# A change to a kernel

A Trainium2 kernel in raw Bass. Each change is traced through the code before it is run; then its result is given, and at the end why.

## The inputs

From the reference program:

~~~python
D_MODEL = 1024
BATCH = 1
SEQ = 512
DEPTH = 1
HEAD_DIM = 64
ATTN_GROUPS = ((128, 1), (512, 4), (2048, 16))
HEADS_PER_GROUP = 4
N_ATTN_HEADS = HEADS_PER_GROUP * len(ATTN_GROUPS)
ATTN_WIDTH = N_ATTN_HEADS * HEAD_DIM
BLK = 128
ROPE_THETA = 10000.0
SGU_CHUNK = 128
SGU_GROUPS = 12
SGU_GROUP_DIM = 64
SGU_WIDTH = SGU_GROUPS * SGU_GROUP_DIM
IN_WIDTH = 3 * ATTN_WIDTH + 2 * SGU_WIDTH + 2 * D_MODEL
SPLITS = (ATTN_WIDTH, 2 * ATTN_WIDTH, 3 * ATTN_WIDTH, 3 * ATTN_WIDTH + 2 * SGU_WIDTH, 3 * ATTN_WIDTH + 2 * SGU_WIDTH + D_MODEL)
N_EXPERTS = 32
TOP_K = 4
D_EXPERT = D_MODEL
SWIGLU_LIMIT = 7.0
SWIGLU_ALPHA = 1.702
MOE_BLOCK = 128
EPS = 1e-6
NEG_INF = -1e30
kernel_name = "hybrid_dilated_attn_sgu_moe"
_drawn_inputs = setup_inputs
def setup_inputs(seed: int = 0) -> dict:
    key = jax.random.key(seed)
    ks = jax.random.split(key, 20)
    f32 = jnp.float32
    nrm = lambda k, shape, scale: jax.random.normal(k, shape, f32) * scale
    x = jax.random.normal(ks[0], (BATCH, SEQ, D_MODEL), f32)
    offset = jax.random.randint(ks[1], (BATCH, 1), 0, 1024, dtype=jnp.int32)
    positions = offset + jnp.arange(SEQ, dtype=jnp.int32)[None, :]
    return {
        "x": x,
        "positions": positions,
        "norm1_g": 1.0 + nrm(ks[2], (DEPTH, D_MODEL), 0.02),
        "w_in": nrm(ks[3], (DEPTH, D_MODEL, IN_WIDTH), D_MODEL ** -0.5),
        "q_norm_g": 1.0 + nrm(ks[4], (DEPTH, HEAD_DIM), 0.02),
        "k_norm_g": 1.0 + nrm(ks[5], (DEPTH, HEAD_DIM), 0.02),
        "sgu_ln_g": 1.0 + nrm(ks[6], (DEPTH, SGU_WIDTH), 0.02),
        "sgu_ln_b": nrm(ks[7], (DEPTH, SGU_WIDTH), 0.02),
        "w_spatial": nrm(ks[8], (DEPTH, SGU_GROUPS, SGU_CHUNK, SGU_CHUNK), SGU_CHUNK ** -0.5),
        "b_spatial": 1.0 + nrm(ks[9], (DEPTH, SGU_GROUPS, SGU_CHUNK), 0.1),
        "w_branch_a": nrm(ks[10], (DEPTH, ATTN_WIDTH, D_MODEL), ATTN_WIDTH ** -0.5),
        "w_branch_b": nrm(ks[11], (DEPTH, SGU_WIDTH, D_MODEL), SGU_WIDTH ** -0.5),
        "w_out": nrm(ks[12], (DEPTH, D_MODEL, D_MODEL), D_MODEL ** -0.5),
        "norm2_g": 1.0 + nrm(ks[13], (DEPTH, D_MODEL), 0.02),
        "w_router": nrm(ks[14], (DEPTH, D_MODEL, N_EXPERTS), D_MODEL ** -0.5),
        "b_router": nrm(ks[15], (DEPTH, N_EXPERTS), 0.01),
        "w_gate_up": nrm(ks[16], (DEPTH, N_EXPERTS, D_MODEL, 2 * D_EXPERT), D_MODEL ** -0.5),
        "b_gate_up": nrm(ks[17], (DEPTH, N_EXPERTS, 2 * D_EXPERT), 0.01),
        "w_down": nrm(ks[18], (DEPTH, N_EXPERTS, D_EXPERT, D_MODEL), D_EXPERT ** -0.5),
        "b_down": nrm(ks[19], (DEPTH, N_EXPERTS, D_MODEL), 0.01),
    }
def setup_inputs(seed=0):
    import zlib
    import numpy as np
    out = dict(_drawn_inputs(seed))
    spreads = {}
    factors = {'q_norm_g': 5.157, 'k_norm_g': 7.281, 'b_gate_up': 8.0, 'b_down': 8.0, 'sgu_ln_b': 3.037}
    for name, (base, spread) in spreads.items():
        noise = np.random.default_rng([zlib.crc32(name.encode()), seed]).standard_normal(out[name].shape)
        drawn = base * np.exp(spread * noise) if base else spread * noise
        out[name] = __import__('jax').numpy.asarray(drawn.astype(out[name].dtype))
    for name, factor in factors.items():
        out[name] = (out[name] * factor).astype(out[name].dtype)
    return out
~~~

## The kernel

This version passes the check below. Parts that the changes do not touch are left out, as marked.

~~~python
from contextlib import ExitStack
import numpy as np
import concourse.bass as bass
from concourse import mybir
P = 128
F32 = mybir.dt.float32
F32R = mybir.dt.float32r
I32 = mybir.dt.int32
U32 = mybir.dt.uint32
ALU = mybir.AluOpType
ACT = mybir.ActivationFunctionType
AX_X = mybir.AxisListType.X
WIDTHS = (64, 96, 128)
# ... lines 14 to 30 left out
    def __init__(self, eng, sem, before=0):
        self.eng, self.sem, self.before, self.n = eng, sem, before, 0
# ... lines 33 to 36 left out
def hybrid_layer(nc, x, positions, norm1_g, w_in, q_norm_g, k_norm_g, sgu_ln_g, sgu_ln_b, w_spatial,
                 b_spatial, w_branch_a, w_branch_b, w_out, norm2_g, w_router, b_router, w_gate_up,
                 b_gate_up, w_down, b_down, out):
    _, T, D = x.shape
    TT = T // P
    KD = D // P
    HD = q_norm_g.shape[1]
    HALF = HD // 2
    AW = w_branch_a.shape[1]
    KA = AW // P
    HEADS = AW // HD
    GROUPS = 3
    HPG = HEADS // GROUPS
    GW = HPG * HD
    SG = w_spatial.shape[1]
    SW = SG * HD
# ... lines 53 to 56 left out
    CW = 256
    PAIRS = D // CW
# ... lines 59 to 61 left out
    SCALE = float(HD) ** -0.5
    LIMIT, ALPHA = 7.0, 1.702
    COL_V = 3 * AW + SW
    COL_U = 3 * AW
    COL_GA = 3 * AW + 2 * SW
    COL_GB = COL_GA + D
# ... lines 68 to 70 left out
    with ExitStack() as ctx:
        def sb(name, shape, dt=F32):
            return ctx.enter_context(nc.sbuf_tensor(name, shape, dt))
        def sem(name):
            return ctx.enter_context(nc.semaphore(name))
        SLOT = 2 * F
        WORK = 20480
        with ExitStack() as parts:
            def part(name, tiles, width):
                return parts.enter_context(nc.sbuf_tensor(name, [P, tiles, width], F32R))
            merged_high = part("merged_high", KD, T)
            buf_h1 = part("buf_h1", KD, CW)
            attn_high = part("attn_high", KA, T)
            buf_h2 = part("buf_h2", KD, CW)
            buf_h3 = part("buf_h3", KD, CW)
            sgu_high = part("sgu_high", KA, T)
            buf_s = [part(f"buf_s{s}", KD, CW) for s in range(4)]
            h_high = part("h_high", KD, T)
            h_low = part("h_low", KD, T)
            merged_low = part("merged_low", KD, T)
            buf_h0 = part("buf_h0", KD, CW)
            attn_low = part("attn_low", KA, T)
            sgu_low = part("sgu_low", KA, T)
        ring = sb("ring", [P, RING, SLOT])
        flat = ring[:, :, :].rearrange("p s n -> p (s n)")
        qk = flat[:, 0:2 * TT * AW].rearrange("p (k t n) -> p k t n", k=2, t=TT)
        at = 2 * TT * AW
        vtok = flat[:, at:at + TT * AW].rearrange("p (t n) -> p t n", t=TT)
        at += TT * AW
        utok = flat[:, at:at + TT * SW].rearrange("p (t n) -> p t n", t=TT)
        at += TT * SW
        ztok = flat[:, at:at + TT * SW].rearrange("p (t n) -> p t n", t=TT)
        assert at + TT * SW <= 8 * SLOT
        xr = flat[:, 0:TT * D].rearrange("p (t n) -> p t n", t=TT)
        trig = flat[:, TT * D:TT * D + 4 * 8 * HALF].rearrange("p (a u c) -> p a u c", a=4, c=HALF)
        at_h2 = KD * T + CH + KA * T
# ... lines 107 to 121 stand in the diff
        wsp_raw = work[:, o_a:o_a + SG * P].rearrange("p (g s) -> p g s", g=SG)
        bsp_raw = work[0:SG, o_a + SG * P:o_a + SG * P + P]
        lnb = work[:, o_s:o_s + 2 * SW].rearrange("p (a n) -> p a n", a=2)
        hf = work[:, o_a:o_a + TT * D].rearrange("p (t n) -> p t n", t=TT)
        hfT = work[:, o_h:o_h + KD * T].rearrange("p (k t) -> p k t", k=KD)
        xgT = work[:, o_qk:o_qk + KD * P].rearrange("p (k c) -> p k c", k=KD)
        yrow = work[:, o_qk + D:o_qk + 2 * D]
        xg_tok = work[:, o_qk + 4 * D:o_qk + 5 * D]
        gu_tok = work[:, o_qk + 2 * D:o_qk + 4 * D].rearrange("p (b n) -> p b n", b=4)
        bsum = work[:, o_h:o_h + TT * D].rearrange("p (t n) -> p t n", t=TT)
        gate = work[:, o_h:o_h + D].rearrange("p (k c) -> p k c", k=KF)
# ... lines 133 to 143 left out
        sc = sb("sc", [P, 2, 1024])
# ... lines 145 to 147 left out
        ident = sb("ident", [P, P])
        upper = sb("upper", [P, P])
        ones = sb("ones", [P, P])
        wspT = sb("wspT", [P, SG, P])
# ... lines 152 to 159 left out
        pick = sb("pick", [HPG, 2, P])
        bsp = sb("bsp", [P, SG])
# ... lines 162 to 206 left out
        bank = ctx.enter_context(nc.psum_tensor("bank", [P, 8, 512], F32))
        y_acc = nc.dram_tensor("y_acc", [T + P, D], F32, kind="Internal").ap()
        hf_rows = nc.dram_tensor("hf_rows", [T + P, D], F32, kind="Internal").ap()
        y_halves = y_acc.rearrange("t (h n) -> (t h) n", h=2)
        s_x, s_g1, s_small, s_g2, s_bdn = (
            sem("x_loaded"), sem("g1_loaded"), sem("small_loaded"), sem("g2_loaded"), sem("bdn_loaded"))
        psum_clear, trig_ready, trig_done = sem("psum_clear"), sem("trig_ready"), sem("trig_done")
# ... lines 214 to 220 stand in the diff
        dve_step, act_step, pool_step = sem("dve_step"), sem("act_step"), sem("pool_step")
        dve_moe = sem("dve_moe_step")
        rms_sum, rms_var, rms_root, xr_ready = sem("rms_sum"), sem("rms_var"), sem("rms_root"), sem("xr_ready")
        setup_t, setup_e = sem("setup_transposed"), sem("setup_evacuated")
        hT_t, hT_e = sem("hT_transposed"), sem("hT_evacuated")
        proj_done, proj_read = sem("proj_done"), sem("proj_read")
# ... lines 227 to 229 left out
        score_done, max_done, prob_done = sem("score_done"), sem("max_done"), sem("prob_done")
        pt_t, pt_e, o_done, o_read = sem("probT_done"), sem("probT_evacuated"), sem("o_done"), sem("o_read")
        ztok_ready, utok_ready, ln_var, ln_root, ln_done = (
            sem("z_gelu"), sem("u_gelu"), sem("ln_var"), sem("ln_root"), sem("ln_done"))
        ml_t, ml_e, gexp_in, gexp, wrow_ready = sem("ml_t"), sem("ml_e"), sem("gexp_in"), sem("gexp"), sem("wrow_ready")
        mix_done, mix_read = sem("mix_done"), sem("mix_read")
        spread_done, spread_read = sem("spread_done"), sem("spread_read")
        sgu_t, sgu_e = sem("sgu_transposed"), sem("sgu_evacuated")
        gate_done, gate_read, y_done, y_read = sem("gate_done"), sem("gate_read"), sem("branch_done"), sem("branch_read")
        part_b, merged = sem("part_b"), sem("merged")
# ... lines 240 to 278 left out
        CONSTS = 5
# ... lines 280 to 286 left out
        def heads(ap, width):
            return ap[:, 0:HPG * width].rearrange("p (h w) -> p h w", h=HPG)
# ... lines 289 to 292 left out
        def chunk_src(n):
            if n < 9:
                return w_in, n * CW, KD
            if n < 12:
                return w_in, COL_V + (n - 9) * CW, KD
            if n < 15:
# ... lines 299 to 310 stand in the diff
        def high_at(n):
            return n % 3 if n < 9 else (n - 9) % 2 if n < 15 else 3 + (n - 15) % 4
        def k_tiles(n):
# ... lines 314 to 316 left out
        def low(n):
            return low_mem[raw_at(n)][:, 0:k_tiles(n), :]
        def high(n):
            return high_mem[high_at(n)][:, 0:k_tiles(n), :]
        def chunk_used(n):
            if n < 15:
                return proj_done, TT * (n + 1)
            if n < 15 + 4 * PAIRS:
                i, part = divmod(n - 15, 4)
                return (gate_done, y_done)[part // 2], 4 * i + 2 * (part % 2) + 2
            return out_done, OUT_ORDER.index((TT - 1, n - 15 - 4 * PAIRS)) + 1
        chunk_turn = [sum(raw_at(m) == raw_at(n) for m in range(n + 1)) for n in range(CHUNKS)]
        def split_high(eng, n, loaded=None):
            eng.wait_ge(s_chunk[raw_at(n)], 16 * chunk_turn[n] if loaded is None else loaded)
            eng.copy(high(n), raw(n)).then_inc(high_made, 1)
        def split_low(eng, n, made=None):
            eng.wait_ge(high_made, n + 1 if made is None else made)
            eng.tensor_tensor(low(n), raw(n), high(n).bitcast(F32), ALU.subtract).then_inc(low_made, 1)
        @block.sync
        def _(sp):
            for t in range(TT):
                sp.dma_start(xs[:, t, :], x[0, t * P:(t + 1) * P, :]).then_inc(s_x, 16)
            last = {}
            for n in range(CHUNKS):
                w, c, k = chunk_src(n)
                at = raw_at(n)
                if at in last:
                    sp.wait_ge(*chunk_used(last[at]))
# ... lines 345 to 358 left out
            branches, outs = (y_done, 4 * PAIRS), [chunk_used(CHUNKS - PAIRS + c) for c in range(PAIRS)]
# ... lines 360 to 364 left out
            sp.wait_ge(y_read, 4 + 4 * PAIRS)
# ... lines 366 to 395 left out
        def _(pool):
            step = Steps(pool, pool_step)
            pool.sem_inc(rows_free, 1)
            pool.sem_inc(merged, 1)
            step(pool.memset(ident[:, :], 0.0))
            pool.affine_select(out=ident[:, :], in_=ident[:, :], compare_op=ALU.not_equal, fill=1.0, base=0,
                               pattern=[[-1, P]], channel_multiplier=1).then_inc(consts, 1)
# ... lines 403 to 407 left out
            ins.then_inc(consts, 1)
# ... lines 409 to 421 left out
            pool.iota(pcol[:, 1:2], pattern=[[1, 1]], base=T + 1, channel_multiplier=1,
                      allow_small_or_imprecise_dtypes=True).then_inc(consts, 1)
            step(pool.memset(pick[:, :, :], 1.0))
            pool.affine_select(out=pick[:, :, :].rearrange("p i (a d) -> p i a d", a=2),
                               in_=pick[:, :, :].rearrange("p i (a d) -> p i a d", a=2),
                               compare_op=ALU.is_equal, fill=0.0, base=0,
                               pattern=[[-1, 2], [-2, 2], [0, HD]], channel_multiplier=1).then_inc(consts, 1)
# ... lines 429 to 431 left out
            pool.affine_select(out=wsp_raw, in_=wsp_raw, compare_op=ALU.is_ge, fill=0.0, base=0,
                               pattern=[[0, SG], [-1, P]], channel_multiplier=1).then_inc(consts, 1)
            split_low(pool, 2)
            for kind in range(2):
                for n in range(3 * kind + 3, 3 * kind + 6):
                    split_low(pool, n)
                for t in range(TT):
                    pool.wait_ge(scaled, kind * TT + t + 1)
                    v = qk[:, kind, t, :].rearrange("p (h d) -> p h d", d=HD)
                    pool.tensor_tensor(v, v, qkg[:, kind, :].unsqueeze(1).to_broadcast([P, HEADS, HD]),
                                       ALU.mult).then_inc(gained, 1)
            for n in range(9, 15):
                split_low(pool, n)
            for t in range(TT):
# ... lines 446 to 456 stand in the diff
                    pool.tensor_tensor(m, m, pt[:, jj * T:jj * T + T], ALU.add).then_inc(merged, 1)
                for jj in range(2):
                    pool.wait_ge(merged_split, 2 * i + jj + 1)
                    m = mergedT[:, bass.ds(2 * i + jj, 1), :].rearrange("p a t -> p (a t)")
# ... lines 461 to 467 stand in the diff
                      allow_small_or_imprecise_dtypes=True)
            pool.iota(slots_twice, pattern=[[0, 2], [1, HW]], base=0, channel_multiplier=0,
                      allow_small_or_imprecise_dtypes=True)
# ... lines 471 to 474 left out
            def gather(cls):
                rows = slice(0, WIDTHS[cls])
                pool.indirect_dma_start(xg_tok[rows, :], None, hf_rows,
                                        bass.IndirectOffsetOnAxis(ap=idx_next[rows, 0:1], axis=0)
# ... lines 479 to 482 left out
            pool.sem_inc(gather_turn, 1)
# ... lines 484 to 487 left out
            with pool.Fori(0, items) as i:
# ... lines 489 to 491 left out
                pool.sem_inc(gather_turn, 1)
# ... lines 493 to 495 left out
                pool.sem_inc(add_turn, 1)
# ... lines 497 to 504 left out
                pool.sem_inc(rows_free, 1)
        @block.scalar
        def _(ae):
            ae.sem_inc(yrow_ready, 1)
            ae.dma_start(g1[:, :], norm1_g[0].rearrange("(k p) -> p k", p=P),
                         allow_slow_non_contiguous=True).then_inc(s_g1, 16)
            for dst, src in smalls:
                ae.dma_start(dst, src, allow_slow_non_contiguous=True).then_inc(s_small, 16)
# ... lines 513 to 521 left out
            for k in range(KD):
                ae.wait_ge(hT_t, k + 1)
                ae.activation(h_high[:, k, :], bank[:, k % 4, :], ACT.Copy, scale=g1[:, k:k + 1]).then_inc(hT_high, 1)
            ae.sem_inc(proj_read, 2)
            for kind in range(3):
                for g in range(GROUPS):
                    for t in range(TT):
                        n = kind * 12 + g * TT + t
                        ae.wait_ge(proj_done, n + 1)
                        dst = (qk[:, kind] if kind < 2 else vtok)[:, t, g * GW:(g + 1) * GW]
                        ae.copy(dst, bank[:, n % 2, 0:CW]).then_inc(proj_read, 1)
# ... lines 533 to 538 left out
                if kind < 2:
                    ae.wait_ge(proj_read, 2 + 12 * (kind + 1))
                    for t in range(TT):
# ... lines 542 to 544 left out
                        ae.activation(sc[:, m % 2, 0:AW], qk[:, kind, t, :], ACT.Square).then_inc(sq_done, 1)
                    ae.wait_ge(hvar, kind + 1)
                    ae.activation(hss[:, kind], hss[:, kind], ACT.Sqrt).then_inc(hroot, 1)
            for b in range(SETUP):
                ae.wait_ge(setup_t, b + 1)
                src = bank[:, 4 + b % 4, :]
# ... lines 551 to 565 left out
            for s in range(SLOTS):
                if s < 12:
                    ae.wait_ge(pair_t, s + 1)
                    g, r = divmod(s, 4)
                    ae.copy(qkT[:, (r // 2) * KA + 2 * g + r % 2, :], bank[:, 6, :]).then_inc(pair_e, 1)
                if s < 24:
                    ae.wait_ge(proj_done, 36 + s + 1)
                    c, t = divmod(s, TT)
                    dst = ztok if c < 3 else utok
                    ae.copy(dst[:, t, (c % 3) * CW:(c % 3 + 1) * CW], bank[:, s % 2, 0:CW]).then_inc(proj_read, 1)
                    if t == 1 and 0 < c < 5:
                        split_high(ae, 10 + c)
                if s % 2 == 1 and 5 <= s < 29:
                    exps((s - 5) // 2)
                if s == 12 or s == 24:
                    half, ready = (ztok, ztok_ready) if s == 12 else (utok, utok_ready)
# ... lines 582 to 628 stand in the diff
                    ae.wait_ge(y_read, 4 + 4 * PAIRS)
                else:
                    ae.wait_ge(rms2_sum, t)
# ... lines 632 to 648 left out
            ae.activation(ge, ge, ACT.Exp).then_inc(topexp, 1)
            ae.wait_ge(gatesT_t, 1)
            ae.copy(gatesT, bank[0:E, 7, :]).then_inc(gatesT_e, 1)
            for t in range(TT):
                ae.wait_ge(bsum_done, t + 1)
                b = 2 * (t % 2)
                ae.copy(bsum[:, t, :], bank[:, b:b + 2, :].rearrange("p a n -> p (a n)")).then_inc(bsum_read, 1)
# ... lines 656 to 663 left out
            with ae.Fori(0, items) as i:
                cls = ae.value_load(meta_i[0:1, bass.ds(i + 2 * MI, 1)], min_val=0, max_val=2)
                def gates_part(N):
                    for h in range(2):
                        ae.wait_ge(gu_done, 2 * i + h + 1)
                        ae.copy(gu_tok[:, h, :], bank[:, h, :]).then_inc(gu_out_a, 1)
                        ae.wait_ge(gated, 2 * i + h + 1)
                        ae.activation(sg[:, 4 * h:4 * h + 4, 0:N], gate[:, 4 * h:4 * h + 4, 0:N], ACT.Sigmoid,
                                      scale=ALPHA).then_inc(sig_done, 1)
# ... lines 673 to 675 left out
                def scale_rows(dst, src):
# ... lines 677 to 679 left out
                    ae.activation(dst, src, ACT.Copy, scale=slot_now[:, 1:2]).then_inc(yrow_ready, 1)
# ... lines 681 to 685 left out
        def _(ve):
# ... lines 687 to 691 left out
            ve.tensor_scalar(rs[:, :], ss[:, :], 1.0 / D, EPS, ALU.mult, ALU.add).then_inc(rms_var, 1)
            ve.wait_ge(rms_root, 1)
            step(ve.reciprocal(rs[:, :], rs[:, :]))
            for t in range(TT):
                ve.tensor_scalar(xr[:, t, :], xs[:, t, :], rs[:, t:t + 1], None, ALU.mult).then_inc(xr_ready, 1)
# ... lines 697 to 701 left out
            ve.wait_ge(consts, 3)
# ... lines 703 to 705 left out
            ve.wait_ge(consts, 2)
# ... lines 707 to 711 left out
            for which, dst in ((0, trig[:, 2]), (1, trig[:, 3])):
# ... lines 713 to 715 left out
                src = ang
                for part in TWO_PI:
                    step(ve.scalar_tensor_tensor(out=dst, in0=n_t, scalar=-part, in1=src, op0=ALU.mult, op1=ALU.add))
                    src = dst
                step(ve.tensor_scalar(dst, dst, 0.5 * float(np.pi) * which, PI_IN, ALU.add, ALU.min))
                step(ve.tensor_scalar(dst, dst, -PI_IN, None, ALU.max))
            ve.sem_inc(trig_ready, 1)
            ve.wait_ge(trig_done, 2)
            for kind in range(2):
# ... lines 725 to 733 left out
                ve.tensor_scalar(hss[:, kind], hss[:, kind], 1.0 / HD, EPS, ALU.mult, ALU.add).then_inc(hvar, 1)
                ve.wait_ge(hroot, kind + 1)
                step(ve.reciprocal(hss[:, kind], hss[:, kind]))
                for t in range(TT):
                    ve.tensor_tensor(q4(t), q4(t), hss[:, kind, t, :].unsqueeze(2).to_broadcast([P, HEADS, HD]),
                                     ALU.mult).then_inc(scaled, 1)
                for t in range(TT):
# ... lines 741 to 753 left out
                    ve.sem_inc(roped, 1)
            def mask_max(u):
                W = unit_width(u)
                ve.wait_ge(score_done, u + 1)
# ... lines 758 to 762 left out
                step(ve.tensor_reduce(mstat[:, u, :], heads(sc[:, u % 2, :], W), AX_X, ALU.max))
                ve.tensor_scalar(nmstat[:, u, :], mstat[:, u, :], -SCALE, None, ALU.mult).then_inc(max_done, 1)
            def read_pt(u):
                ve.wait_ge(pt_t, u + 1)
                ve.wait_ge(o_done, u)
                n = HPG * unit_width(u)
                ve.tensor_copy(pt[:, 0:n], bank[:, 4:6, :].rearrange("p a n -> p (a n)")[:, 0:n]).then_inc(pt_e, 1)
            def read_o(u):
                g, j = divmod(u, 4)
                ve.wait_ge(o_done, u + 1)
# ... lines 773 to 778 stand in the diff
                if s % 2 == 1 and 7 <= s < 31:
# ... lines 780 to 785 stand in the diff
                        ve.bn_stats(bn[:, t, 0, :], ztok[:, t, 0:SW // 2])
                        step(ve.bn_stats(bn[:, t, 1, :], ztok[:, t, SW // 2:SW]))
                        step(ve.bn_aggr(mv[:, t, :], bn[:, t, :, :]))
                        ve.tensor_scalar(mv[:, t, 1:2], mv[:, t, 1:2], EPS, None, ALU.add).then_inc(ln_var, 1)
                if s == 18:
                    ve.wait_ge(ln_root, 1)
                    step(ve.reciprocal(mv[:, :, 1], mv[:, :, 1]))
# ... lines 793 to 844 stand in the diff
                ve.wait_ge(out_done, n + 1)
                v = xs[:, t, c * CW:(c + 1) * CW]
                ve.tensor_tensor(v, v, bank[:, n % 2, 0:CW], ALU.add).then_inc(out_read, 1)
            def norm_var(t):
                ve.wait_ge(rms2_sum, t + 1)
                ve.tensor_scalar(rs[:, t:t + 1], ss[:, t:t + 1], 1.0 / D, EPS, ALU.mult, ALU.add).then_inc(rms2_var, 1)
            def norm_hf(t):
                ve.wait_ge(rms2_root, t + 1)
                step(ve.reciprocal(rs[:, t:t + 1], rs[:, t:t + 1]))
                ve.scalar_tensor_tensor(out=hf[:, t, :], in0=xs[:, t, :], scalar=rs[:, t:t + 1], in1=g2b,
                                        op0=ALU.mult, op1=ALU.mult).then_inc(hf_ready, 1)
            norms = {x1_at[0] + 2: (norm_var, 0), x1_at[0] + 3: (norm_hf, 0), x1_at[0] + 4: (norm_var, 1),
                     x1_at[0] + 5: (norm_hf, 1), x1_at[2] + 1: (norm_var, 2), x1_at[2] + 2: (norm_hf, 2)}
            for n in range(len(OUT_ORDER)):
# ... lines 859 to 861 left out
                if n in norms:
                    part, t = norms[n]
# ... lines 864 to 874 left out
            ve.tensor_tensor(ge, top[:, :, 0:TOPK], top[:, :, 0:1].to_broadcast([P, TT, TOPK]),
                             ALU.subtract).then_inc(topd, 1)
# ... lines 877 to 950 left out
            with ve.Fori(0, items) as i:
# ... lines 952 to 967 left out
                def add_bias(dst, b, cls, bias):
                    src = bank[:, b, :].rearrange("p (k c) -> p k c", k=4)
                    if cls == 0:
                        b, src = 3, bank[:, 2 + b % 2, :].rearrange("p (k a c) -> p k a c", k=4, a=2)[:, :, b // 2, :]
# ... lines 972 to 976 left out
                    if b == 1:
                        rest = slice(0, 3, 2)
                        split = "p k (c w) -> p k c w"
# ... lines 980 to 997 left out
                def experts_part(cls):
                    step_v.n = n_steps
                    if cls == 0:
                        ve.scalar_tensor_tensor(out=idx[:, :], in0=row_f, scalar=2.0, in1=pcol[:, 2:3],
                                                op0=ALU.mult, op1=ALU.add).then_inc(now_ready, 1)
                        ve.sem_inc(gu_out_b, 2)
# ... lines 1004 to 1013 left out
        def _(pe):
            pe.wait_ge(psum_clear, 1)
            pe.wait_ge(consts, 1)
# ... lines 1017 to 1024 left out
            def three_passes(out_ap, high_a, low_a, high_b, low_b, first, last):
                pe.matmul(out_ap, high_a, high_b, start=first, stop=False)
                pe.matmul(out_ap, high_a, low_b, start=False, stop=False)
                return pe.matmul(out_ap, low_a, high_b, start=False, stop=last)
            def project(out_bank, group, t, n):
                wh, wl = high(n), low(n)
# ... lines 1031 to 1035 left out
            with pe.Fori(0, 3) as kind:
                for g in range(GROUPS):
                    pe.wait_ge(low_made, 3 * kind + g + 1)
                    for t in range(TT):
                        n = g * TT + t
                        pe.wait_ge(proj_read, 12 * kind + n + 1)
                        project(n % 2, g, t, g).then_inc(proj_done, 1)
            pe.wait_ge(consts, CONSTS)
            pe.wait_ge(s_small, 16 * SMALL)
            for b in range(SETUP):
                if b >= 4:
                    pe.wait_ge(setup_e, b - 3)
                for a in range(4):
                    dst = bank[:, 4 + b % 4, :]
# ... lines 1050 to 1068 left out
            def scores(u):
# ... lines 1070 to 1079 left out
                ins.then_inc(score_done, 1)
            def transpose_p(u):
# ... lines 1082 to 1084 left out
                dst = bank[:, 4:6, :].rearrange("p a n -> p (a n)")
# ... lines 1086 to 1102 left out
            for s in range(SLOTS):
                if s < 24:
                    c, t = divmod(s, TT)
                    if t == 0:
                        pe.wait_ge(low_made, 9 + c + 1)
                    pe.wait_ge(proj_read, 36 + s + 1)
# ... lines 1109 to 1112 left out
                if s % 2 == 1 and 5 <= s < 29:
                    scores((s - 5) // 2)
                if s % 2 == 1 and 7 <= s < 31:
# ... lines 1116 to 1165 stand in the diff
                pe.wait_ge(low_made, m + 1)
                if n >= 2:
                    pe.wait_ge(out_read, n - 1)
# ... lines 1169 to 1175 stand in the diff
            def transpose_hf(t):
                pe.wait_ge(hf_ready, t + 1)
                if t >= 2:
                    pe.wait_ge(hf_e, t - 1)
                for k in range(KD):
                    ins = pe.transpose(bank[:, 2 + 4 * (t % 2) + k // 4, (k % 4) * P:(k % 4 + 1) * P],
                                       hf[:, t, k * P:(k + 1) * P], ident[:, :])
# ... lines 1183 to 1190 left out
            for n in range(len(OUT_ORDER)):
                out_product(n)
                if n in router:
                    part, t = router[n]
# ... lines 1195 to 1340 left out
~~~

## The check

Each version is built for the chip and then run in the instruction-level simulator with its race detector on. The run must end, and the outputs must be finite and agree with the reference within bounds. A version can fail by a data race, a semaphore race, a deadlock, NaN or inf, wrong values, a read of memory that it has not written, or a refusal by the build. The simulator fills memory that was never written with NaN and refuses most reads of bytes that still belong to an earlier tile.

## Change 1, to the kernel above

~~~diff
--- before.py
+++ after.py
@@ -107,15 +107,13 @@
         raw_mem = [flat[:, (8 + s) * SLOT:(9 + s) * SLOT] for s in range(4)] + [flat[:, at_h2:at_h2 + CH]]
         low_mem = buf_s + [buf_h2]
         high_mem = [buf_s[2], buf_s[3], buf_h3, buf_h0, buf_h1, buf_h2, buf_h3]
-        mlrow = flat[0:HPG, 0:6 * T].rearrange("p (a g t) -> p a g t", a=2, g=GROUPS)
-        wrow = flat[0:HPG, 6 * T:9 * T].rearrange("p (g t) -> p g t", g=GROUPS)
-        mrow = flat[0:HPG, 9 * T:10 * T]
-        drow = flat[0:HPG, 10 * T:11 * T]
         work = sb("work", [P, WORK])
         o_x, o_h, o_qk, o_a, o_s = 0, 4096, 8192, 14336, 17408
         xs = work[:, o_x:o_x + TT * D].rearrange("p (t n) -> p t n", t=TT)
         qkT = work[:, o_qk:o_qk + 12 * T].rearrange("p (k t) -> p k t", k=12)
         mergedT = work[:, o_qk:o_qk + KD * T].rearrange("p (k t) -> p k t", k=KD)
+        rows = work[0:HPG, o_qk:o_qk + 8 * T].rearrange("p (r t) -> p r t", t=T)
+        mrows, lrows, mrow, drow = rows[:, 0:GROUPS], rows[:, GROUPS:2 * GROUPS], rows[:, 6], rows[:, 7]
         attnT = work[:, o_a:o_a + KA * T].rearrange("p (k t) -> p k t", k=KA)
         bias_raw = work[0:E, o_qk:o_qk + 2 * F]
         bdn = work[0:E, o_qk + (KD * T) + D:o_qk + (KD * T) + 2 * D]
@@ -214,7 +212,7 @@
         consts2, ln_scaled = sem("moe_consts_made"), sem("ln_scaled")
         s_chunk = [sem(f"chunk_loaded{s}") for s in range(5)]
         high_made, low_made = sem("chunk_high_made"), sem("chunk_low_made")
-        attn_rest = sem("attn_low")
+        attn_rest, last_split, last_rest, last_merged = sem("attn_low"), sem("last_merged_high"), sem("last_merged_low"), sem("last_merged")
         hT_high, attn_split, sgu_split, merged_split, merged_rest = (
             sem("hT_high"), sem("attn_high"), sem("sgu_high"), sem("merged_high"), sem("merged_low"))
         consts = sem("consts_made")
@@ -299,12 +297,14 @@
                 return w_in, COL_U + (n - 12) * CW, KD
             if n < 15 + 4 * PAIRS:
                 i, s = divmod(n - 15, 4)
-                w, c, k = [(w_in, COL_GA, KD), (w_in, COL_GB, KD), (w_branch_a, 0, KA), (w_branch_b, 0, KA)][s]
+                w, c, k = [(w_in, COL_GB, KD), (w_in, COL_GA, KD), (w_branch_b, 0, KA), (w_branch_a, 0, KA)][s]
                 return w, c + i * CW, k
             return w_out, (n - 15 - 4 * PAIRS) * CW, KD
         CHUNKS = 15 + 5 * PAIRS
         OUT_ORDER = [(t, c) for t in (0, 1) for c in range(PAIRS - 1)] + [(0, PAIRS - 1), (1, PAIRS - 1)]
         OUT_ORDER += [(t, c) for t in (2, 3) for c in range(PAIRS)]
+        BANK_OF = (0, 1, 2, 3, 6, 7)
+        SPREAD_BANK = (2, 3, 6, 7, 2, 3)
         x1_at = [OUT_ORDER.index((t, PAIRS - 1)) for t in range(TT)]
         def raw_at(n):
             return (0, 1, 4)[n % 3] if n < 9 else (n - 9) % 2 if n < 15 else (n - 15) % 4
@@ -446,11 +446,15 @@
                 pool.wait_ge(ln_scaled, t + 1)
                 step(pool.tensor_tensor(ztok[:, t, :], ztok[:, t, :], lnb[:, 0, :], ALU.mult))
                 pool.tensor_tensor(ztok[:, t, :], ztok[:, t, :], lnb[:, 1, :], ALU.add).then_inc(ln_done, 1)
-            split_low(pool, 15)
-            split_low(pool, 16)
-            with pool.Fori(0, PAIRS) as i:
-                for part in (2, 3, 0, 1):
-                    split_low(pool, 15 + part, 4 * i + 16 + part + (4 if part < 2 else 0))
+            for n in range(15, 19):
+                split_low(pool, n)
+            for k in range(KA):
+                pool.wait_ge(attn_split, k + 1)
+                pool.tensor_tensor(attn_low[:, k, :], attnT[:, k, :], attn_high[:, k, :].bitcast(F32),
+                                   ALU.subtract).then_inc(attn_rest, 1)
+            with pool.Fori(0, PAIRS - 1) as i:
+                for part in range(3):
+                    split_low(pool, 19 + part, 4 * i + 20 + part)
                 for jj in range(2):
                     pool.wait_ge(part_b, 2 * i + jj + 1)
                     m = mergedT[:, bass.ds(2 * i + jj, 1), :].rearrange("p a t -> p (a t)")
@@ -461,7 +465,8 @@
                     m_high = merged_high[:, bass.ds(2 * i + jj, 1), :].rearrange("p a t -> p (a t)")
                     m_low = merged_low[:, bass.ds(2 * i + jj, 1), :].rearrange("p a t -> p (a t)")
                     pool.tensor_tensor(m_low, m, m_high.bitcast(F32), ALU.subtract).then_inc(merged_rest, 1)
-            for n in (17 + 4 * PAIRS, 18 + 4 * PAIRS):
+                split_low(pool, 22, 4 * i + 23)
+            for n in range(15 + 4 * PAIRS, CHUNKS):
                 split_low(pool, n)
             pool.wait_ge(out_done, 1)
             pool.iota(slots_iota, pattern=[[1, T]], base=0, channel_multiplier=0,
@@ -582,47 +587,57 @@
                     ae.wait_ge(proj_read, 2 + 36 + s)
                     for t in range(TT):
                         ae.activation(half[:, t, :], half[:, t, :], ACT.Gelu).then_inc(ready, 1)
+                if s == 29:
+                    ae.wait_ge(score_done, 12)
+                    split_high(ae, 15)
+                if s == 30:
+                    split_high(ae, 16)
                 if s == 16:
                     ae.wait_ge(ln_var, TT)
                     ae.activation(mv[:, :, 1], mv[:, :, 1], ACT.Sqrt).then_inc(ln_root, 1)
             for a in range(2):
                 for g in range(GROUPS):
                     ae.wait_ge(ml_t, 3 * a + g + 1)
-                    src, dst = bank[0:HPG, 2 + 3 * a + g, :], mlrow[:, a, g, :]
+                    src, dst = bank[0:HPG, 2 + 3 * a + g, :], rows[:, 3 * a + g]
                     if g > 0:
                         dst = dst.rearrange("p (m s) -> p s m", s=4)
                         src = src.rearrange("p (s m) -> p s m", s=4)
                     ae.copy(dst, src).then_inc(ml_e, 1)
-            ae.wait_ge(score_done, 12)
-            split_high(ae, 15)
-            ae.wait_ge(gexp_in, 1)
-            ae.activation(wrow, wrow, ACT.Exp, scale=SCALE).then_inc(gexp, 1)
             for k in range(KA):
                 ae.wait_ge(sgu_t, k + 1)
-                ae.copy(sgu_high[:, k, :], bank[:, 2 + k, :]).then_inc(sgu_split, 1)
-            split_high(ae, 16)
+                ae.copy(sgu_high[:, k, :], bank[:, BANK_OF[k], :]).then_inc(sgu_split, 1)
+            split_high(ae, 17)
+            split_high(ae, 18)
+            ae.wait_ge(gexp_in, 1)
+            ae.activation(mrows, mrows, ACT.Exp, scale=SCALE).then_inc(gexp, 1)
+            def gate_sigmoid(n, part, jj):
+                ae.wait_ge(gate_done, n + 1)
+                ae.activation(sc[:, part, jj * T:jj * T + T], bank[:, 4 * jj + part, :], ACT.Sigmoid).then_inc(gate_read, 1)
+            for n in range(4):
+                gate_sigmoid(n, n // 2, n % 2)
             for k in range(KA):
                 ae.wait_ge(spread_read, k + 1)
                 ae.copy(attn_high[:, k, :], attnT[:, k, :]).then_inc(attn_split, 1)
-            ae.sem_inc(gate_read, 4)
-            with ae.Fori(0, PAIRS) as i:
-                for ab in range(2):
-                    for jj in range(2):
-                        n = 4 * i + 2 * ab + jj
-                        ae.wait_ge(gate_done, n + 1)
-                        ae.wait_ge(y_read, n + 1)
-                        ae.activation(sc[:, ab, jj * T:jj * T + T], bank[:, 4 * jj + ab, :],
-                                      ACT.Sigmoid).then_inc(gate_read, 1)
-                        part = 2 + jj if ab == 0 else jj
-                        turns = chunk_turn[15 + part] + (1 if ab else 0)
-                        split_high(ae, 15 + part, 16 * (i + turns))
+            def split_pair(i, split, done):
+                def chunk(part):
+                    split_high(ae, 19 + part, 16 * (i + chunk_turn[19 + part]))
+                chunk(0)
+                chunk(1)
+                chunk(2)
                 for jj in range(2):
-                    ae.wait_ge(merged, 2 * i + jj + 2)
+                    ae.wait_ge(done, 2 * i + jj + 2 if done is merged else jj + 1)
                     m = mergedT[:, bass.ds(2 * i + jj, 1), :].rearrange("p a t -> p (a t)")
                     m_high = merged_high[:, bass.ds(2 * i + jj, 1), :].rearrange("p a t -> p (a t)")
-                    ae.copy(m_high, m).then_inc(merged_split, 1)
-            for n in (17 + 4 * PAIRS, 18 + 4 * PAIRS):
-                split_high(ae, n)
+                    ae.copy(m_high, m).then_inc(split, 1)
+                chunk(3)
+            with ae.Fori(0, PAIRS - 1) as i:
+                split_pair(i, merged_split, merged)
+                for part in range(2):
+                    for jj in range(2):
+                        n = 4 * i + 4 + 2 * part + jj
+                        ae.wait_ge(y_read, n + 1)
+                        gate_sigmoid(n, part, jj)
+            split_pair(PAIRS - 1, last_split, last_merged)
             def norm_square(t):
                 ae.wait_ge(out_read, x1_at[t] + 1)
                 if t == 0:
@@ -773,6 +788,11 @@
                 for i in range(2):
                     ins = ve.tensor_copy(order_cols(attnT[:, 2 * g + i, :], g, j), bank[:, 7, i * P:(i + 1) * P])
                 ins.then_inc(o_read, 1)
+            def mix(g):
+                ve.wait_ge(mix_done, g + 1)
+                u_g = utok[:, :, g * HD:(g + 1) * HD]
+                ve.scalar_tensor_tensor(out=u_g, in0=bank[:, g % 2, 0:TT * HD].rearrange("p (t d) -> p t d", t=TT),
+                                        scalar=bsp[:, g:g + 1], in1=u_g, op0=ALU.add, op1=ALU.mult).then_inc(mix_read, 1)
             for s in range(SLOTS):
                 if s % 2 == 1 and 5 <= s < 29:
                     mask_max((s - 5) // 2)
@@ -780,6 +800,11 @@
                     read_pt((s - 7) // 2)
                 if s % 2 == 0 and 8 <= s < 31:
                     read_o((s - 8) // 2)
+                if s >= 25:
+                    if s == 25:
+                        ve.wait_ge(utok_ready, TT)
+                    for g in (2 * s - 50, 2 * s - 49):
+                        mix(g)
                 if s == 14:
                     for t in range(TT):
                         ve.wait_ge(ztok_ready, t + 1)
@@ -793,52 +818,52 @@
                     for t in range(TT):
                         ve.tensor_scalar(ztok[:, t, :], ztok[:, t, :], mv[:, t, 0:1], mv[:, t, 1:2],
                                          ALU.subtract, ALU.mult).then_inc(ln_scaled, 1)
-            ve.wait_ge(utok_ready, TT)
-            for g in range(SG):
-                ve.wait_ge(mix_done, g + 1)
-                u_g = utok[:, :, g * HD:(g + 1) * HD]
-                ve.scalar_tensor_tensor(out=u_g, in0=bank[:, g % 2, 0:TT * HD].rearrange("p (t d) -> p t d", t=TT),
-                                        scalar=bsp[:, g:g + 1], in1=u_g, op0=ALU.add, op1=ALU.mult).then_inc(mix_read, 1)
+            for k in range(KA):
+                ve.wait_ge(sgu_split, k + 1)
+                ve.tensor_tensor(sgu_low[:, k, :], bank[:, BANK_OF[k], :], sgu_high[:, k, :].bitcast(F32),
+                                 ALU.subtract).then_inc(sgu_e, 1)
             ve.wait_ge(ml_e, 6)
-            mr, lr = mlrow[:, 0], mlrow[:, 1]
-            step(ve.tensor_tensor(mrow, mr[:, 0, :], mr[:, 1, :], ALU.max))
-            step(ve.tensor_tensor(mrow, mrow, mr[:, 2, :], ALU.max))
-            ve.tensor_tensor(wrow, mr, mrow.unsqueeze(1).to_broadcast([HPG, GROUPS, T]), ALU.subtract).then_inc(gexp_in, 1)
+            step(ve.tensor_tensor(mrow, mrows[:, 0, :], mrows[:, 1, :], ALU.max))
+            step(ve.tensor_tensor(mrow, mrow, mrows[:, 2, :], ALU.max))
+            ve.tensor_tensor(mrows, mrows, mrow.unsqueeze(1).to_broadcast([HPG, GROUPS, T]), ALU.subtract).then_inc(gexp_in, 1)
             ve.wait_ge(gexp, 1)
-            step(ve.tensor_tensor(lr, lr, wrow, ALU.mult))
-            step(ve.tensor_tensor(drow, lr[:, 0, :], lr[:, 1, :], ALU.add))
-            step(ve.tensor_tensor(drow, drow, lr[:, 2, :], ALU.add))
+            step(ve.tensor_tensor(lrows, lrows, mrows, ALU.mult))
+            step(ve.tensor_tensor(drow, lrows[:, 0, :], lrows[:, 1, :], ALU.add))
+            step(ve.tensor_tensor(drow, drow, lrows[:, 2, :], ALU.add))
             step(ve.reciprocal(drow, drow))
-            ve.tensor_tensor(wrow, wrow, drow.unsqueeze(1).to_broadcast([HPG, GROUPS, T]), ALU.mult).then_inc(wrow_ready, 1)
+            ve.tensor_tensor(mrows, mrows, drow.unsqueeze(1).to_broadcast([HPG, GROUPS, T]), ALU.mult).then_inc(wrow_ready, 1)
             for k in range(KA):
                 ve.wait_ge(spread_done, k + 1)
-                ve.tensor_tensor(attnT[:, k, :], attnT[:, k, :], bank[:, 2 + k, :], ALU.mult).then_inc(spread_read, 1)
+                ve.tensor_tensor(attnT[:, k, :], attnT[:, k, :], bank[:, SPREAD_BANK[k], :], ALU.mult).then_inc(spread_read, 1)
             ve.sem_inc(y_read, 4)
-            for k in range(KA):
-                ve.wait_ge(sgu_split, k + 1)
-                ve.tensor_tensor(sgu_low[:, k, :], bank[:, 2 + k, :], sgu_high[:, k, :].bitcast(F32),
-                                 ALU.subtract).then_inc(sgu_e, 1)
-            for k in range(KA):
-                ve.wait_ge(attn_split, k + 1)
-                ins = ve.tensor_tensor(attn_low[:, k, :], attnT[:, k, :], attn_high[:, k, :].bitcast(F32), ALU.subtract)
-            ins.then_inc(attn_rest, 1)
-            with ve.Fori(0, PAIRS) as i:
+            def merge_pair(i, last):
                 for ab in range(2):
                     for jj in range(2):
                         n = 4 * i + 2 * ab + jj
                         ve.wait_ge(y_done, n + 1)
-                        ve.wait_ge(gate_read, n + 1 + 4)
+                        ve.wait_ge(gate_read, n + 1)
+                        m = mergedT[:, bass.ds(2 * i + jj, 1), :].rearrange("p a t -> p (a t)")
                         if ab == 0:
-                            dst = mergedT[:, bass.ds(2 * i + jj, 1), :].rearrange("p a t -> p (a t)")
+                            dst = m
                         else:
                             dst = pt[:, jj * T:jj * T + T]
                             ve.wait_ge(merged, 2 * i + 1)
-                        step_ins = ve.tensor_tensor(dst, bank[:, 4 * jj + 2 + ab, :], sc[:, ab, jj * T:jj * T + T],
-                                                    ALU.mult)
-                        step_ins.then_inc(y_read, 1)
+                        ve.tensor_tensor(dst, bank[:, 4 * jj + 2 + ab, :], sc[:, ab, jj * T:jj * T + T],
+                                         ALU.mult).then_inc(y_read, 1)
                         if ab == 1:
                             ve.wait_ge(y_read, n + 1 + 4)
-                            ve.sem_inc(part_b, 1)
+                            if last:
+                                ve.tensor_tensor(m, m, dst, ALU.add).then_inc(last_merged, 1)
+                            else:
+                                ve.sem_inc(part_b, 1)
+            with ve.Fori(0, PAIRS - 1) as i:
+                merge_pair(i, False)
+            merge_pair(PAIRS - 1, True)
+            for jj in range(2):
+                ve.wait_ge(last_split, jj + 1)
+                k = 2 * (PAIRS - 1) + jj
+                ve.tensor_tensor(merged_low[:, k, :], mergedT[:, k, :], merged_high[:, k, :].bitcast(F32),
+                                 ALU.subtract).then_inc(last_rest, 1)
             ve.wait_ge(s_x, 16 * 2 * TT)
             def add_out(n):
                 t, c = OUT_ORDER[n]
@@ -1116,50 +1141,64 @@
                     transpose_p((s - 7) // 2)
                 if s % 2 == 0 and 8 <= s < 31:
                     weighted((s - 8) // 2)
+                if s >= 25:
+                    if s == 25:
+                        pe.wait_ge(ln_done, TT)
+                        pe.wait_ge(proj_read, 62)
+                    for g in (2 * s - 50, 2 * s - 49):
+                        if g >= 2:
+                            pe.wait_ge(mix_read, g - 1)
+                        pe.matmul(bank[:, g % 2, 0:TT * HD].rearrange("p (t d) -> p t d", t=TT), wspT[:, g, :],
+                                  ztok[:, :, g * HD:(g + 1) * HD], start=True, stop=True).then_inc(mix_done, 1)
             pe.wait_ge(o_read, 12)
             for a, stat in enumerate((mstat, lstat)):
                 for g in range(GROUPS):
                     for j in range(4):
                         ins = pe.transpose(bank[0:HPG, 2 + 3 * a + g, j * P:(j + 1) * P], stat[:, 4 * g + j, :], ident[:, :])
                     ins.then_inc(ml_t, 1)
-            pe.wait_ge(ln_done, TT)
-            pe.wait_ge(proj_read, 62)
-            for g in range(SG):
-                if g >= 2:
-                    pe.wait_ge(mix_read, g - 1)
-                pe.matmul(bank[:, g % 2, 0:TT * HD].rearrange("p (t d) -> p t d", t=TT), wspT[:, g, :],
-                          ztok[:, :, g * HD:(g + 1) * HD], start=True, stop=True).then_inc(mix_done, 1)
-            pe.wait_ge(ml_e, 6)
-            pe.wait_ge(wrow_ready, 1)
-            pe.wait_ge(consts, CONSTS)
-            for k in range(KA):
-                g, i = divmod(k, 2)
-                pe.matmul(bank[:, 2 + k, :], pick[:, i, :], wrow[:, g, :], start=True, stop=True).then_inc(spread_done, 1)
             pe.wait_ge(mix_read, SG)
             for k in range(KA):
-                pe.wait_ge(spread_read, k + 1)
+                if k >= 2:
+                    pe.wait_ge(ml_e, BANK_OF[k] - 1)
                 for t in range(TT):
-                    ins = pe.transpose(bank[:, 2 + k, t * P:(t + 1) * P], utok[:, t, k * P:(k + 1) * P], ident[:, :])
+                    ins = pe.transpose(bank[:, BANK_OF[k], t * P:(t + 1) * P], utok[:, t, k * P:(k + 1) * P], ident[:, :])
                 ins.then_inc(sgu_t, 1)
-            pe.wait_ge(sgu_e, KA)
-            with pe.Fori(0, PAIRS) as i:
-                for part in range(4):
-                    wh, wl = high(15 + part), low(15 + part)
-                    pe.wait_ge(low_made, 4 * i + 16 + part)
-                    if part == 2:
-                        pe.wait_ge(attn_rest, 1)
+            def part_product(i, part, jj, free, count):
+                wh, wl = high(15 + part), low(15 + part)
+                pe.wait_ge(low_made, 4 * i + 16 + part)
+                xh, xl, kt = ((h_high, h_low, KD) if part < 2 else (sgu_high, sgu_low, KA) if part == 2 else
+                              (attn_high, attn_low, KA))
+                pe.wait_ge(free, count)
+                cols = slice(jj * P, (jj + 1) * P)
+                for k in range(kt):
+                    ins = three_passes(bank[:, 4 * jj + part, :], wh[:, k, cols], wl[:, k, cols],
+                                       xh[:, k, :], xl[:, k, :], k == 0, k == kt - 1)
+                ins.then_inc(gate_done if part < 2 else y_done, 1)
+            part_product(0, 0, 0, sgu_e, 1)
+            part_product(0, 0, 1, ml_e, 6)
+            part_product(0, 1, 0, sgu_e, 2)
+            part_product(0, 1, 1, sgu_e, KA)
+            pe.wait_ge(wrow_ready, 1)
+            for k in range(KA):
+                if k >= 4:
+                    pe.wait_ge(spread_read, k - 3)
+                g, i = divmod(k, 2)
+                pe.matmul(bank[:, SPREAD_BANK[k], :], pick[:, i, :], mrows[:, g, :], start=True, stop=True
+                          ).then_inc(spread_done, 1)
+            def branches(i):
+                for part in (2, 3):
+                    if part == 3:
+                        pe.wait_ge(attn_rest, KA)
                     for jj in range(2):
-                        free = gate_read if part < 2 else y_read
-                        xh, xl, kt = ((h_high, h_low, KD) if part < 2 else (attn_high, attn_low, KA) if part == 2 else
-                                      (sgu_high, sgu_low, KA))
-                        pe.wait_ge(free, 4 * i + 2 * (part % 2) + jj + 1)
-                        cols = slice(jj * P, (jj + 1) * P)
-                        for k in range(kt):
-                            ins = three_passes(bank[:, 4 * jj + part, :], wh[:, k, cols], wl[:, k, cols],
-                                               xh[:, k, :], xl[:, k, :], k == 0, k == kt - 1)
-                        ins.then_inc(gate_done if part < 2 else y_done, 1)
+                        part_product(i, part, jj, y_read, 4 * i + 2 * (part - 2) + jj + 1)
+            with pe.Fori(0, PAIRS - 1) as i:
+                branches(i)
+                for part in range(2):
+                    for jj in range(2):
+                        part_product(i + 1, part, jj, gate_read, 4 * i + 2 * part + jj + 1)
+            branches(PAIRS - 1)
             pe.wait_ge(merged_rest, 2 * PAIRS - 2)
-            pe.wait_ge(gate_read, 4 + 4 * PAIRS)
+            pe.wait_ge(gate_read, 4 * PAIRS)
             def out_product(n):
                 t, c = OUT_ORDER[n]
                 m = 15 + 4 * PAIRS + c
@@ -1169,7 +1208,7 @@
                 tokens = slice(t * P, (t + 1) * P)
                 for k in range(KD):
                     if n == 0 and k == KD - 2:
-                        pe.wait_ge(merged_rest, 2 * PAIRS)
+                        pe.wait_ge(last_rest, 2)
                     ins = three_passes(bank[:, n % 2, 0:CW], merged_high[:, k, tokens], merged_low[:, k, tokens],
                                        high(m)[:, k, :], low(m)[:, k, :], k == 0, k == KD - 1)
                 ins.then_inc(out_done, 1)
~~~

### Trace

1. Hunks in order.
 - Row statistics move from `flat` to `rows` in `work`, at `o_qk`, under `qkT`/`mergedT`.
 - New semaphores `last_split`, `last_rest`, `last_merged`.
 - `chunk_src`: the B gate and B branch become parts 0 and 2, A becomes 1 and 3. `BANK_OF` and `SPREAD_BANK` are added.
 - Pool: four early low splits, `attn_low` moved here, merge loop over PAIRS-1.
 - ACT: chunks 15/16 split at s=29/30, `sgu_high` through `BANK_OF`, first gates early, `split_pair`.
 - DVE: `mix` in slots 25 and up, `sgu_low` before the row statistics, spread through `SPREAD_BANK`, `merge_pair`, last low part here.
 - PE: mix in slots, sgu transposes before spread, first gates before spread, `branches`, last wait on `last_rest`.

2. Do `rows` collide? They take words 8192 to 12288 on partitions 0-3. `qkT` there is last read by `scores(11)`. ACT writes `rows` after `ml_t`, which PE increments after all scores. `mergedT` is first written after `y_done` 1, behind the spread matmuls, and TensorE matmuls complete in program order. `mrows`, `lrows`, `mrow`, `drow` are rows 0-2, 3-5, 6, 7, each written before it is read. Closed.

3. Do the new high-chunk times overwrite live tokens? With parts under `flat`, `buf_h1` is 4096-6144, inside the k tokens, last transposed in slots below 12; it is written at s=30. `buf_h2` (9216-11264) and `buf_h3` lie on `utok`/`ztok`. `split_high(ae, 17)` follows `sgu_t` 6, so every `utok` transpose is done. `sgu_high` on `ztok` follows `mix_read` 12. Holders of the upper words in the left-out lines cannot be checked.

4. Mix in slots. s=25 does g=0,1; s=30 does g=10,11. PE at s=25 waits `ln_done` 4 and `proj_read` 62 = 2+36+24, so banks 0/1 are free. DVE waits `utok_ready` 4, produced by ACT at s=24. PE mix(2) at s=26 needs `mix_read` 1, given by DVE at s=25 after `read_pt(9)`, whose transpose is PE's earlier s=25 work. PE mix(4) needs `mix_read` 3, from DVE s=26 after `read_o(9)`; PE's `weighted(9)` precedes mix(2). At s=30, `weighted(11)` precedes g=10,11. No cycle.

5. Banks for sgu. Statistics fill 2 to 7 and ACT reads them in that order. k=2 needs bank 2: `BANK_OF[k] - 1` = 1. k=3: 2. k=4, bank 6: 5. k=5, bank 7: 6. All right. ACT reads each, `sgu_split` orders DVE's read, `sgu_e` counts it.

6. First gates. Bank 0 waits `sgu_e` 1; bank 4 waits `ml_e` 6; bank 1 waits `sgu_e` 2; bank 5 waits `sgu_e` 6, its statistics already read under `ml_e` 6. Low counts 16 and 17 come from splits at s=29/30, ahead of anything PE must supply here. ACT's four sigmoids match gate order; `sc` is free because PE has passed its P transposes.

7. Spread. PE passed `sgu_e` 6, so banks 2, 3, 6, 7 are free for k=0..3. k=4 reuses bank 2 after `spread_read` 1, k=5 reuses bank 3 after `spread_read` 2. Here PE knows only that DVE finished k=0 and 1. The removed `consts` wait is covered by PE's wait before setup.

8. Who frees bank 2 for branch part 2, jj=0? `branches(0)` calls `part_product(0, 2, 0, y_read, 1)`, writing bank 4*0+2 = 2, and jj=1 writes bank 6 with `y_read` 2. Bank 2 was last read by DVE k=4, bank 6 by DVE k=2. The supply is `ve.sem_inc(y_read, 4)`, standing alone after the DVE multiplies, with no `ve.wait_ge(spread_read, ...)` before it.

9. Does that increment mean completion? The Trainium skill's PSUM page says semaphore operations are sequencer instructions, which wait only for earlier instructions to be dispatched; a trailing increment is no completion signal. The kernel shows the same care elsewhere: `ve.wait_ge(y_read, n + 1 + 4)` stands before `ve.sem_inc(part_b, 1)`. So `y_read` can be 4 once k=5 has been dispatched, with k=4 still running.

10. Does another wait close it? `low_made` 18 comes from chunk 17, split before `gexp_in`, hence before spread. `attn_rest` 6 would cover all reads, but is waited only when `part == 3`, after both part 2 products. PE's last `spread_read` wait is 2. Before the change PE waited `spread_read` 1 to 6 and then `sgu_e` 6, so the bare increment did not guard a bank. Nothing printed now orders DVE's bank 2 read at k=4, or its bank 6 read at k=2, before PE's write.

11. Can they meet in time? The k=5 matmul sits between k=4 and the branch product, and DVE may lag several multiplies of 512 fp32 elements behind PE. The dispatch of k=5 needs only `spread_done` 6, so PE may start bank 2 while k=4 reads it.

12. Attention low. Pool waits `attn_split` k+1, ACT waits `spread_read` k+1; six increments meet `attn_rest` KA. Both inputs are in SBUF, legal for Pool.

13. Gate and branch pairing: part 0 GB with part 2 sgu and w_branch_b, part 1 GA with part 3 attn. Products use `sc[:, ab]` and bank 4*jj+2+ab, so pairs agree.

14. Merge loop. i=0, n=4: ACT waits `y_read` 5 = 4+1, freeing `sc`; PE waits `gate_read` 1 for bank 0. i=1 part 2 waits `y_read` 5, part 3 waits 7, real completions. Middle i=2: merged for jj=0 is 6 = 1+5. Last i=3: `merged` 7 = 1+6 frees `pt`; DVE waits `y_read` 19 or 20, adds, and `last_merged` 1/2 lets ACT make the high part, then `last_rest` 2. Chunks 31-34 use turn `chunk_turn[19+part]` + 3. Pool and ACT both take chunk 22 after the merge. `gate_read` totals 16. Closed.

15. The counts and the bank map hold elsewhere. The first fault is the unguarded reuse of banks 2 and 6 after spread, through a bare sequencer increment. Forecast: the race detector reports PE's first part 2 branch product against DVE's spread multiply. The remaining doubt is whether the simulator gives that increment completion meaning, and the left-out lines.

Verdict before the run: it fails with a data race (chance of passing: 27 in 100).

### Result

The version failed with a data race.

~~~text
PsumBankConflict: PSUM bank conflict (core 0): PE WRITE(bank) and the earlier DVE READ(bank) both use PSUM bank 2, partitions 0-31, and nothing orders them: the earlier instruction is DVE instruction #266 and engine PE is only synchronized with DVE instructions through #263.
Prior Instruction I-1787 : DVE TensorTensor wait:S[spread_done]>=5 out=[dt.float32@work_set+16384:[[20480, 128], [1, 512]]] in=[dt.float32@work_set+16384:[[20480, 128], [1, 512]], dt.float32@bank_set+1024:[[4096, 128], [1, 512]]] op=AluOpType.mult  update:S[spread_read]++1
Current Instruction I-3893 :  PE Matmult wait:S[branch_read]>=R[PE_tmp_3890] out=[dt.float32@bank_set+1024:[[4096, 128], [1, 512]]] in=[dt.float32r@sgu_high_set:[[3072, 128], [1, 512]], dt.float32r@buf_h2_set:[[2048, 128], [1, 128]]] start_tensor_calc=True stop_tensor_calc=False tile_size=(128, 128) tile_position=(0, 0) 
~~~

## Trying a fix

Steps 8 to 10 found it. DVE #266, waiting `spread_done`>=5, is their k=4 read of bank 2; #263 is k=1, PE's `spread_read` 2. The matmul waiting on `branch_read` is `y_read`'s branch product. DVE's bare increment needs all six completions before it; this also covers bank 6.

~~~diff
--- before.py
+++ after.py
@@ -836,4 +836,5 @@
                 ve.wait_ge(spread_done, k + 1)
                 ve.tensor_tensor(attnT[:, k, :], attnT[:, k, :], bank[:, SPREAD_BANK[k], :], ALU.mult).then_inc(spread_read, 1)
+            ve.wait_ge(spread_read, KA)
             ve.sem_inc(y_read, 4)
             def merge_pair(i, last):
~~~

`y_read` reaches 4 only after all six spread multiplies have completed, so PE's waits for 1 to 4 cover banks 2, 3, 6 and 7. All six `spread_done` need only `spread_read` 1 and 2, so the new wait closes no cycle, and no count changes. `part_b` already has its completion wait. The remaining risk is a conflict that this one hid, most likely in a left-out line that uses the moved buffers; the printed later counts agree. Chance of passing: 82 in 100.

The patched version read memory that it had not written, or went out of bounds.

~~~text
RuntimeError: Attempt to read data for sbuf tensor buf_h2 (id: 9) accessed memory that's potentially conflicting with
  - ring (line 73, 
~~~

### A second try, on top of the first

The race message is gone, and a second fault that it hid shows. The message, cut after line 73, refuses a read of `buf_h2` over bytes belonging to `ring`. `split_pair(PAIRS - 1, ...)` must split output chunks 31 to 34, of KD=8 tiles each. Its `chunk(part)` names 19 + part, so parts 2 and 3 take branch chunks 21 and 22, likely cut by `k_tiles` to KA=6. Chunk 33 in `buf_h2` thus lacks tiles 6 and 7, words 10752 to 11264, where `utok` lay; chunk 34 in `buf_h3` lacks the same two. Pool's `split_low(pool, 33)` then reads all eight tiles. The removed explicit `split_high` loop had the right size. The last pair has to name its own chunks; the `Fori` pairs hold chunks 19 to 30 and keep their form.

~~~diff
--- before.py
+++ after.py
@@ -621,5 +621,8 @@
             def split_pair(i, split, done):
                 def chunk(part):
-                    split_high(ae, 19 + part, 16 * (i + chunk_turn[19 + part]))
+                    if done is merged:
+                        split_high(ae, 19 + part, 16 * (i + chunk_turn[19 + part]))
+                    else:
+                        split_high(ae, 15 + 4 * PAIRS + part)
                 chunk(0)
                 chunk(1)
~~~

Chunks 33 and 34 now get all eight high tiles. Buffer and load count stay the same: `high_at` and `raw_at` repeat every four chunks, and `chunk_turn[31 + part]` is `chunk_turn[19 + part]` + 3. `high_made` still ends in order at 32 to 35, as Pool waits. The wider writes end at word 13312, where `sgu_high` begins. The risk left is a later conflict in the output products or in left-out loads. Chance of passing: 86 in 100.

The patched version passed the check.

The two runs confirm both faults: the wait removed the race, and the sized split removed the refused read. The patched version was not run on a chip. The patch cures both, giving up only the first B-branch product's overlap with the last spread multiply. Try 1 expected a hidden conflict "most likely in a left-out line"; it stood in the printed `split_pair`. Try 2's `k_tiles` reading rested on left-out lines; the passing run bears it out, since its patch leaves the buffers and the wait counts as they were. The cut message does not name the reader, so Pool's `split_low(pool, 33)` is inferred from the printed order; `buf_h3` was not tested alone.

## Why change 1 failed

The deciding rule comes from the Trainium skill's PSUM page: a sequencer increment waits for dispatch, not completion, and two engines in one bank and quadrant at the same time collide. The same bare `sem_inc` was harmless before the change because PE's sgu transposes waited for every multiply's own increment. The repair's `ve.wait_ge(spread_read, KA)` rests on those attached increments. A chip is exposed too when the accesses overlap, with an error and mostly wrong data for the reader.

The second rule is about the peeled trip: a helper that takes its tile count from a chunk's number must be given the number of the chunk it really handles, or of one with the same tile count, as the `Fori` trips do. Buffers and turns that agree do not make the sizes agree.

The trace in hindsight. Steps 8 to 10 decided the first fault, and the run settles step 15's doubt whether the checker credits the bare increment.

Step 14's "Closed." is false. The turns of chunks 31-34 agree as it says, but the tile counts of parts 2 and 3 do not; the first try's refused read of `buf_h2` pointed to part 2. Step 15's "hold elsewhere" is true of semaphore counts and banks, but not of tile counts. Step 11's remark on k=5's dispatch was a guess.

To carry over. When a change moves a PSUM reuse ahead of waits on the readers' own completion, check that the wait left is met only after the last reader has completed: for example by an increment attached to that reader or to a drain behind it on its engine, or through a chain of waits that starts at such an increment, as with a `sem_inc` placed behind a wait for it. When a peeled last trip handles another kind of chunk, compare tile counts as well as turns.
